# A change to a kernel

A Trainium2 kernel in Tile. Each change is traced through the code before it is run; then its result is given, and at the end why.

## The inputs

From the reference program:

~~~python
D_MODEL = 2048
BATCH = 1
SEQ = 256
DEPTH = 2
N_MIXERS = 4
HEAD_DIM = 128
N_HEADS = D_MODEL // HEAD_DIM
N_KV_HEADS = 4
GROUP = N_HEADS // N_KV_HEADS
INNER = N_HEADS * HEAD_DIM
KV_WIDTH = N_KV_HEADS * HEAD_DIM
IDX_HEADS = 16
IDX_DIM = 64
DSA_TOPK = 256
MOBA_BLOCK = 256
MOBA_TOPK = 3
RET_HEADS = 8
RET_QK_DIM = D_MODEL // RET_HEADS
RET_V_DIM = 2 * RET_QK_DIM
RET_INNER = RET_HEADS * RET_V_DIM
RET_CHUNK = 128
Q_BLOCK = 128
ROPE_THETA = 10000.0
EPS = 1e-6
NEG = -1e30
A_WIDTHS = (INNER, KV_WIDTH, KV_WIDTH, INNER, IDX_HEADS * IDX_DIM, IDX_DIM, IDX_HEADS)
B_WIDTHS = (INNER, KV_WIDTH, KV_WIDTH, INNER)
C_WIDTHS = (RET_HEADS * RET_QK_DIM, RET_HEADS * RET_QK_DIM, RET_INNER, RET_INNER)
D_WIDTHS = (INNER, INNER, INNER, INNER, N_HEADS)
DEPTH_2 = 1
NSA_HEADS = 8
NSA_KV_HEADS = 2
NSA_GROUP = NSA_HEADS // NSA_KV_HEADS
NSA_DIM = NSA_HEADS * HEAD_DIM
NSA_KV_DIM = NSA_KV_HEADS * HEAD_DIM
CMP_BLOCK = 32
CMP_STRIDE = 16
SEL_BLOCK = 64
SEL_TOPK = 16
def setup_inputs(seed=0):
    out = dict(first_inputs(seed))
    for name, value in second_inputs(seed + 1).items():
        if name != "x":
            out[name + "_2"] = value
    return out
def setup_inputs(seed=0):
    import zlib
    import numpy as np
    out = dict(_drawn_inputs(seed))
    spreads = {}
    factors = {'a_norm': 2.769,
     'a_q_norm': 8.0,
     'a_k_norm': 8.0,
     'b_norm': 8.0,
     'b_q_norm': 8.0,
     'b_k_norm': 8.0,
     'norm1_w_2': 17.15,
     'dn_norm_w_2': 60.224,
     'cmp_pe_k_2': 200.0,
     'cmp_pe_v_2': 200.0,
     'norm2_w_2': 31.648,
     'norm_f_w_2': 21.952,
     'cmp_w1_k_2': 14.158,
     'cmp_w2_k_2': 14.779,
     'cmp_w1_v_2': 4.279,
     'cmp_w2_v_2': 3.425}
    for name, (base, spread) in spreads.items():
        noise = np.random.default_rng([zlib.crc32(name.encode()), seed]).standard_normal(out[name].shape)
        drawn = base * np.exp(spread * noise) if base else spread * noise
        out[name] = __import__('jax').numpy.asarray(drawn.astype(out[name].dtype))
    for name, factor in factors.items():
        out[name] = (out[name] * factor).astype(out[name].dtype)
    return out
~~~

## The kernel

This version passes the check below. Parts that the changes do not touch are left out, as marked.

~~~python
import math
from collections import deque
from contextlib import ExitStack
import numpy as np
import concourse.bass as bass
import concourse.tile as tile
from concourse import mybir
from concourse._compat import with_exitstack
F32 = mybir.dt.float32
F32R = mybir.dt.float32r
AF = mybir.ActivationFunctionType
ALU = mybir.AluOpType
AX = mybir.AxisListType
P = 128
T = 256
D = 2048
EPS = 1e-6
NEG = -1e30
SCALE = 128.0 ** -0.5
D_FF = 5632
class Kern:
    def __init__(self, ctx, tc, d, out, stop=None):
        self.tc, self.nc, self.d, self.out, self.stop = tc, tc.nc, d, out, stop
        self.sb = ctx.enter_context(tc.tile_pool(name="sb", bufs=1))
        self.dr = ctx.enter_context(tc.tile_pool(name="dr", bufs=1, space=bass.MemoryType.DRAM))
        self.parked = self.dr.tile([T, D], F32, name="parked")
        self.ps = ctx.enter_context(tc.tile_pool(name="ps", bufs=1, space=bass.MemoryType.PSUM))
        self.bg = {}
        self.rate = {"a": 0.7}
        self.credit = {}
        self.later = []
        self.flip = False
        self.finished = set()
    def w2(self, name, dt=F32):
        return self.sb.tile([P, 512], dt, tag="w2", bufs=28, name=name)
    def ev(self, name, dt=F32):
        return self.sb.tile([P, 512], dt, tag="ev", bufs=8, name=name)
    def slot(self, name, dt=F32):
        self.flip = not self.flip
        return self.sb.tile([P, 2, 512], dt, tag="hi" if self.flip else "lo", bufs=8, name=name)
    def pair(self, name, dt=F32):
        b = self.slot(name, dt)
        return [b[:, 0], b[:, 1]]
    def small(self, n, name):
        if n <= 8:
            return self.sb.tile([P, n], F32, tag="small", bufs=64, name=name)
        return self.sb.tile([P, n], F32, tag="mid", bufs=6, name=name)
    def bank(self, name):
        return self.ps.tile([P, 512], F32, tag="at", bufs=4, name=name)
    def junk(self):
        return self.sb.tile([P, 512], mybir.dt.bfloat16, tag="junk", bufs=1, name="junk")
    def start(self, name, gen, chain="a"):
        self.bg.setdefault(chain, deque()).append((name, gen))
    def defer(self, n, fn):
        self.later.append([n, fn])
    def flush(self, until=lambda: False):
        while self.later and not until():
            self.later.pop(0)[1]()
    def step(self, chain):
        q = self.bg[chain]
        name, gen = q[0]
        try:
            next(gen)
        except StopIteration:
            q.popleft()
            self.finished.add(name)
    def tick(self):
        due = [e for e in self.later if e[0] <= 0]
        self.later = [e for e in self.later if e[0] > 0]
        for e in self.later:
            e[0] -= 1
        for _, fn in due:
            fn()
        for c in list(self.bg):
            if not self.bg[c]:
                continue
            self.credit[c] = self.credit.get(c, 0.0) + self.rate.get(c, 1.0)
            while self.credit[c] >= 1.0 and self.bg[c]:
                self.credit[c] -= 1.0
                self.step(c)
    def need(self, name):
        self.flush()
        while name not in self.finished:
            chain = next(c for c in self.bg if any(n == name for n, _ in self.bg[c]))
            self.step(chain)
            self.flush()
    @staticmethod
    def ready(*conds):
        while not all(c() for c in conds):
            yield
    def gemm(self, xT, W, c0, n, evac, ng=4, split=False, flip=False):
        nc = self.nc
        pt = [self.ps.tile([P, 512], F32, tag="mm", bufs=4, name="mm") for _ in range(2)]
        for g in range(ng):
            self.flush(lambda: len(xT) > g and xT[g] is not None)
            raw = self.sb.tile([P, 4, n], F32, tag="raw", bufs=3, name="raw")
            src = W[g * 512:(g + 1) * 512, c0:c0 + n].rearrange("(c p) n -> p c n", p=P)
            if split and g == 0:
                nc.sync.dma_start(raw[:, :2], src[:, :2])
                nc.sync.dma_start(raw[:, 2:], src[:, 2:])
            else:
                nc.sync.dma_start(raw, src)
            hi, lo = xT[g]
            for h in range(2):
                wh = self.sb.tile([P, 2, n], F32R, tag="wh", bufs=3, name="wh")
                wl = self.sb.tile([P, 2, n], F32R, tag="wl", bufs=3, name="wl")
                nc.scalar.copy(wh, raw[:, 2 * h:2 * h + 2])
                nc.vector.tensor_tensor(wl, raw[:, 2 * h:2 * h + 2], wh.bitcast(F32), ALU.subtract)
                for c in range(2):
                    kc = 2 * h + c
                    first = g == 0 and kc == 0
                    last = g == ng - 1 and kc == 3
                    for m in range(4 if flip else 0):
                        o = pt[m // 2][:, (m % 2) * T:(m % 2 + 1) * T]
                        ms = slice(m * P, (m + 1) * P)
                        nc.tensor.matmul(o, wh[:, c, ms], hi[:, kc], start=first and m % 2 == 0, stop=False)
                        nc.tensor.matmul(o, wh[:, c, ms], lo[:, kc], start=False, stop=False)
                        nc.tensor.matmul(o, wl[:, c, ms], hi[:, kc], start=False, stop=last and m % 2 == 1)
                    for t in range(0 if flip else 2):
                        o = pt[t][:, :n]
                        xh = hi[:, kc, t * P:(t + 1) * P]
                        xl = lo[:, kc, t * P:(t + 1) * P]
                        nc.tensor.matmul(o, xh, wh[:, c], start=first, stop=False)
                        nc.tensor.matmul(o, xh, wl[:, c], start=False, stop=False)
                        nc.tensor.matmul(o, xl, wh[:, c], start=False, stop=last)
                    self.tick()
        for t in range(2):
            evac(t, self.c2(pt[t]) if flip else pt[t][:, :n])
    @staticmethod
    def c2(ap):
        return ap.rearrange("p (c n) -> p c n", c=2)
    def row_of(self, r):
        nc = self.nc
        b = self.bank("row")
        row = self.sb.tile([P, T], F32, tag="row", bufs=2, name="row")
        dg = self.w2("diag")[:, :T]
        for t in range(2):
            ts = slice(t * P, (t + 1) * P)
            nc.vector.tensor_scalar(dg[:, ts], self.ident, r[t], None, ALU.mult)
            nc.tensor.matmul(b[:, ts], self.ones, dg[:, ts], start=True, stop=True)
        nc.scalar.copy(row, b[:, :T])
        return row[:, None, :].to_broadcast([P, 2, T])
    def gemm_by_tile(self, xT, W, c0, n, evac, ng):
        nc = self.nc
        ws = []
        for g in range(ng):
            raw = self.sb.tile([P, 4, n], F32, tag="raw", bufs=3, name="raw")
            nc.sync.dma_start(
                raw, W[g * 512:(g + 1) * 512, c0:c0 + n].rearrange("(c p) n -> p c n", p=P))
            for h in range(2):
                if g == ng - 1 and h == 1:
                    wh = self.sb.tile([P, 2, n], F32R, tag="wh", bufs=3, name="wh")
                    wl = self.sb.tile([P, 2, n], F32R, tag="wl", bufs=3, name="wl")
                else:
                    wh, wl = self.slot("wh2", F32R), self.slot("wl2", F32R)
                nc.scalar.copy(wh, raw[:, 2 * h:2 * h + 2])
                nc.vector.tensor_tensor(wl, raw[:, 2 * h:2 * h + 2], wh.bitcast(F32), ALU.subtract)
                ws.append((wh, wl))
        for t, a, e in ((0, 0, n), (1, 0, n // 2), (1, n // 2, n)):
            o = self.ps.tile([P, 512], F32, tag="mm", bufs=4, name="mm")[:, :e - a]
            ts = slice(t * P, (t + 1) * P)
            for g in range(ng):
                hi, lo = xT[g]
                for c in range(4):
                    wh, wl = (w[:, c % 2, a:e] for w in ws[2 * g + c // 2])
                    nc.tensor.matmul(o, hi[:, c, ts], wh, start=g == 0 and c == 0, stop=False)
                    nc.tensor.matmul(o, hi[:, c, ts], wl, start=False, stop=False)
                    nc.tensor.matmul(o, lo[:, c, ts], wh, start=False,
                                     stop=g == ng - 1 and c == 3)
            evac(t, a, o)
    def new_T(self):
        hi = self.sb.tile([P, 4, T], F32R, tag="hi", bufs=8, name="hi")
        lo = self.sb.tile([P, 4, T], F32R, tag="lo", bufs=8, name="lo")
        return hi, lo
    def to_T(self, src, gain=None, scale=None):
        nc = self.nc
        hi, lo = self.new_T()
        for h in range(2):
            tp = self.bank("tp").rearrange("p (c n) -> p c n", c=2)
            for c in range(2):
                for t in range(2):
                    nc.tensor.transpose(tp[:, c, t * P:(t + 1) * P], src(t, 2 * h + c), self.ident)
            if gain is None:
                sl = slice(2 * h, 2 * h + 2)
                if scale is None:
                    nc.scalar.copy(hi[:, sl], tp)
                    nc.vector.tensor_tensor(lo[:, sl], tp, hi[:, sl].bitcast(F32), ALU.subtract)
                else:
                    nc.scalar.activation(hi[:, sl], tp, AF.Copy, scale=scale)
                    nc.vector.scalar_tensor_tensor(lo[:, sl], tp, scale, hi[:, sl].bitcast(F32),
                                                   ALU.mult, ALU.subtract)
            else:
                for c in range(2):
                    k = 2 * h + c
                    g = gain[:, k:k + 1]
                    nc.scalar.activation(hi[:, k], tp[:, c], AF.Copy, scale=g)
                    nc.vector.scalar_tensor_tensor(lo[:, k], tp[:, c], g, hi[:, k].bitcast(F32),
                                                   ALU.mult, ALU.subtract)
        return hi, lo
    def x_T(self, j, gain):
        return self.to_T(lambda t, c: self.x[t][j][:, c * P:(c + 1) * P],
                         gain=gain[:, 4 * j:4 * j + 4])
    def rsq(self, out, in_, mul, n, eps=EPS):
        g = self.nc.gpsimd
        v = self.small(n, "rsqv")
        g.tensor_scalar(v, in_, mul, eps, ALU.mult, ALU.add)
        g.tensor_tensor(out, v, self.mhalf[:, :n], ALU.pow)
    def square_sum(self, in_, accum, w=512):
        self.nc.scalar.activation(self.junk()[:, :w], in_, AF.Square, accum_out=accum)
    def norm_rstd(self, ss, dst=None):
        if dst is None:
            dst = [[self.small(1, f"rstd{i}{t}") for t in range(2)] for i in range(3)]
        for t in range(2):
            s = self.small(1, "nsum")
            self.nc.vector.tensor_reduce(s, ss[t], AX.X, ALU.add)
            v = dst[0][t]
            self.rsq(v, s, 1.0 / D, 1)
            self.nc.gpsimd.tensor_scalar(dst[1][t], v, 0.5, None, ALU.mult)
            self.nc.gpsimd.tensor_scalar(dst[2][t], v, v, 1.0 / P, ALU.mult, ALU.mult)
        return dst
    def rope4(self, o, x, tC, tS, scal=None, heads=4, hd=128):
        v = self.nc.vector
# ... lines 223 to 228 left out
        if scal is None:
            v.tensor_tensor(o3, x3, Cb, ALU.mult)
        else:
            v.scalar_tensor_tensor(o3, x3, scal, Cb, ALU.mult, ALU.mult)
        for a, b in ((0, half), (half, 0)):
            Sb = tS[:, None, a:a + half].to_broadcast([P, heads, half])
            if scal is None:
                v.tensor_tensor(t3[:, :, a:a + half], x3[:, :, b:b + half], Sb, ALU.mult)
            else:
                v.scalar_tensor_tensor(t3[:, :, a:a + half], x3[:, :, b:b + half], scal, Sb,
                                       ALU.mult, ALU.mult)
        v.tensor_tensor(o, o, t2, ALU.add)
    def trans4(self, src, dst, scale=None, n=4, eng=None):
        nc = self.nc
        b = self.bank("tr")
        for h in range(n):
            nc.tensor.transpose(b[:, h * P:(h + 1) * P], src[:, h * P:(h + 1) * P], self.ident)
        if scale is not None:
            nc.scalar.activation(dst, b[:, :n * P], AF.Copy, scale=scale)
        else:
            nc.scalar.copy(dst, b[:, :n * P])
    def setup(self):
        nc, d, sb = self.nc, self.d, self.sb
        g1 = self.w2("g1")[:, :P]
        nc.sync.dma_start(g1[:16, :], d["a_norm"].rearrange("a (k p) -> (a k) p", p=P))
        self.ident = sb.tile([P, P], F32, name="ident")
        nc.sync.dma_start(self.ident, d["c_ident"])
        self.x = [[self.w2(f"x{t}{j}") for j in range(4)] for t in range(2)]
        self.load_x(0, d["x"][0])
        zero = self.w2("zero")
        nc.vector.memset(zero, 0.0)
        warm = self.bank("warm")
        for _ in range(2):
            nc.tensor.matmul(warm, zero[:, :P], zero, start=True, stop=True)
        self.mhalf = sb.tile([P, 8], F32, name="mhalf")
        nc.vector.memset(self.mhalf, -0.5)
        self.ones = sb.tile([P, P], F32, name="ones")
        nc.vector.memset(self.ones, 1.0)
        self.gT = sb.tile([P, 64], F32, name="gT")
        b = self.bank("gt")
        nc.tensor.transpose(b[:, 0:16], g1[:16, :], self.ident[:16, :16])
        nc.scalar.copy(self.gT[:, 0:16], b[:, 0:16])
    def load_x(self, j, src):
        for t in range(2):
            self.nc.sync.dma_start(self.x[t][j], src[t * P:(t + 1) * P, j * 512:(j + 1) * 512])
    def park_x(self):
        for j in range(4):
            for t in range(2):
                self.nc.gpsimd.dma_start(self.parked[t * P:(t + 1) * P, j * 512:(j + 1) * 512],
                                         self.x[t][j])
    def fetch_x(self):
        self.x = [[self.w2(f"x{t}{j}") for j in range(4)] for t in range(2)]
        for j in range(4):
            self.load_x(j, self.parked)
    def gains(self):
        nc, d = self.nc, self.d
        g1 = self.w2("g1")[:, :P]
        for i, k in enumerate(("b_norm", "norm1_w_2", "norm2_w_2")):
            nc.gpsimd.dma_start(g1[16 * i:16 * i + 16, :], d[k].rearrange("a (k p) -> (a k) p", p=P))
        def post():
            b = self.bank("gt")
            nc.tensor.transpose(b[:, 0:48], g1[:48, :], self.ident[:48, :48])
            nc.vector.tensor_copy(self.gT[:, 16:64], b[:, 0:48])
        self.defer(16, post)
    def gains2(self):
        nc, d, sb = self.nc, self.d, self.sb
# ... lines 295 to 302 left out
        cols = sb.tile([P, 164], F32, name="cols2")
# ... lines 304 to 307 left out
    def tables(self, rope, qn, kn, wait=0):
        nc, sb = self.nc, self.sb
        tabs = sb.tile([P, 2, 2, 2, P], F32, tag="tabs", bufs=1, name="tabs")
        gb = []
        for nm in (qn, kn):
            g = self.w2("gb")[:, :P]
            gb.append(g)
        def load():
            for g, nm in zip(gb, (qn, kn)):
                nc.sync.dma_start(g, self.d[nm].to_broadcast([P, P]))
        self.defer(wait // 2, load)
        def fill():
            for i in range(2):
                for t in range(2):
                    nc.vector.tensor_tensor(tabs[:, i, t, 0], rope[:, t, 0], gb[i], ALU.mult)
                    for a, b in ((0, 64), (64, 0)):
                        nc.vector.tensor_tensor(tabs[:, i, t, 1, a:a + 64], rope[:, t, 1, a:a + 64],
                                                gb[i][:, b:b + 64], ALU.mult)
        self.defer(wait, fill)
        return tabs
    def load_rope(self, name):
        r = self.sb.tile([P, 2, 2, P], F32, tag="rope", bufs=1, name="rope")
        self.nc.gpsimd.dma_start(r, self.d[name])
        return r
    def attn_qprep(self, t, ps, tabs, r, r2, st):
        ssq = self.small(4, "ssq")
        for h in range(4):
# ... lines 335 to 341 left out
        def post():
            self.trans4(q, qT)
            st[t] = (qT, sc)
        self.defer(1, post)
    def pipeline(self, units, stages):
        n = len(stages)
        for i in range(len(units) + n - 1):
            for k in range(n - 1, -1, -1):
                if 0 <= i - k < len(units):
                    stages[k](units[i - k])
            yield
    def attn_group(self, st, kT, v, mask, o):
# ... lines 354 to 357 left out
        def scores(u):
            t, h0, per = u
            qT, sc = st[t]
            S = (t + 1) * P
# ... lines 362 to 374 left out
        def exps(u):
            t, h0, per = u
            S = (t + 1) * P
            for i in range(per):
                nc.scalar.activation(lgs[u][:, i * S:(i + 1) * S], lgs[u][:, i * S:(i + 1) * S],
                                     AF.Exp, bias=nbs[u][:, i:i + 1],
                                     accum_out=sms[t][:, h0 + i:h0 + i + 1])
        def scaled(u):
            t, h0, per = u
            rs = self.small(4, "rs")
            nc.vector.reciprocal(rs[:, :per], sms[t][:, h0:h0 + per])
            lg = lgs[u].rearrange("p (i n) -> p i n", i=per)
            nc.vector.tensor_tensor(lg, lg, rs[:, :per, None].to_broadcast([P, per, (t + 1) * P]),
                                    ALU.mult)
        def flip(u):
            t, h0, per = u
            S = (t + 1) * P
# ... lines 392 to 417 left out
        yield from self.pipeline(units, [scores, exps, scaled, flip, values])
    def kprep(self, t, ps, tabs, r, r2, kTs):
        nc = self.nc
        ssq = self.small(4, "ssk")
# ... lines 422 to 430 left out
        def post():
            b = self.bank("ktr")
            for h in range(4):
                nc.tensor.transpose(b[:, h * P:(h + 1) * P], k[:, h * P:(h + 1) * P], self.ident)
            for i in range(2):
                nc.scalar.copy(kTs[i].rearrange("p (h s) -> p h s", h=2)[:, :, t * P:(t + 1) * P],
                               b.rearrange("p (h s) -> p h s", h=4)[:, 2 * i:2 * i + 2])
        self.defer(1, post)
    def split_into(self, hi, lo, cs, a):
        self.nc.scalar.copy(hi[:, cs], a)
        self.nc.vector.tensor_tensor(lo[:, cs], a, hi[:, cs].bitcast(F32), ALU.subtract)
    def residual_block(self, j, gain, ss, hT, last=False):
        nc = self.nc
        def evac(t, ps):
            xb = self.x[t][j]
            nc.vector.tensor_tensor(xb, ps, xb, ALU.add)
            self.square_sum(xb, ss[t][:, j:j + 1])
            if t == 1:
                self.defer(1, lambda: hT.append(self.x_T(j, gain)))
        return evac
    def attn_layer(self, hT, stats, w_in, w_out, cols, tabs, mask, next_gain):
        nc = self.nc
        r, rh, r2 = stats
        cq, ck, cv, cg = cols
        kTs = [self.w2(f"kT{i}") for i in range(2)]
        vh, vl = ([self.w2(f"v{i}{t}", F32R) for t in range(2)] for i in "hl")
        row = self.row_of(rh)
        self.gemm(hT, w_in, ck, 512, lambda t, ps: self.kprep(t, ps, tabs, r, r2, kTs))
        def evac_v(t, ps):
            nc.scalar.activation(vh[t], ps, AF.Copy, scale=r[t])
            nc.vector.scalar_tensor_tensor(vl[t], ps, r[t], vh[t].bitcast(F32), ALU.mult, ALU.subtract)
        self.gemm(hT, w_in, cv, 512, evac_v)
        os = []
        for g in range(4):
            st = [None, None]
            self.gemm(hT, w_in, cq + 512 * g, 512,
                      lambda t, ps: self.attn_qprep(t, ps, tabs, r, r2, st))
            if g == 0 and mask == "dsa":
                mask = self.dsa_mask
            o = [self.c2(self.ev(f"o{b}")) for b in range(2)]
            os.append(o)
            kT = kTs[g // 2][:, (g % 2) * T:(g % 2 + 1) * T]
            self.start(("attn", id(o)), self.attn_group(
                st, kT, lambda s, i, g=g: (vh, vl)[i][s][:, g * P:(g + 1) * P], mask, o))
        oT = []
        for g in range(4):
            o = os[g]
            def evac(b, ps, o=o):
                if b == 0:
                    self.need(("attn", id(o)))
                    oT.append(self.new_T())
                gt, th = self.c2(self.w2("gt")), self.c2(self.w2("gth"))
                nc.vector.tensor_tensor(gt, ps, row, ALU.mult)
                nc.scalar.activation(th, gt, AF.Tanh)
                nc.vector.scalar_tensor_tensor(th, th, 1.0, gt, ALU.add, ALU.mult)
                nc.vector.tensor_tensor(th, th, o[b], ALU.mult)
                self.split_into(*oT[-1], slice(2 * b, 2 * b + 2), th)
            self.gemm(hT, w_in, cg + 512 * g, 512, evac, flip=True)
        ss = [self.small(4, f"ss{t}") for t in range(2)]
        nT = []
        for j in range(4):
            self.gemm(oT, w_out, 512 * j, 512, self.residual_block(j, next_gain, ss, nT))
        return nT, self.norm_rstd(ss)
    def index_gemm(self, hT, r):
        nc = self.nc
        qi = [[self.w2(f"qi{i}") for i in range(2)] for _ in range(2)]
        misc = [self.sb.tile([P, 80], F32, tag="imisc", bufs=2, name="imisc") for _ in range(2)]
        rope = self.sb.tile([P, 2, 2, 64], F32, tag="rope64", bufs=1, name="rope64")
        def late():
            nc.sync.dma_start(self.causal, self.d["c_causal"])
            nc.sync.dma_start(rope, self.d["c_rope64"])
        self.causal = self.sb.tile([P, 256], F32, name="causal")
        self.defer(16, late)
        for b in range(3):
            def evac(t, ps):
                for dst, lo, hi in ((qi[t][0], 0, 512), (qi[t][1], 512, 1024), (misc[t], 1024, 1104)):
                    a, e = max(lo, b * 368), min(hi, (b + 1) * 368)
                    if a < e:
                        nc.scalar.activation(dst[:, a - lo:e - lo], ps[:, a - b * 368:e - b * 368],
                                             AF.Copy, scale=r[t])
            self.gemm(hT, self.d["a_w_in"][0], 5120 + b * 368, 368, evac, split=b == 0)
        self.dsa_mask = []
        self.start("topk", self.topk(qi, misc, rope))
    def topk(self, qi, misc, rope):
        nc = self.nc
        kiT = self.w2("kiT")[:, :T]
        kd = [self.w2(f"kd{t}")[:, :P] for t in range(2)]
        for t in range(2):
            self.rope4(kd[t][:, :64], misc[t][:, :64], rope[:, t, 0], rope[:, t, 1], heads=1, hd=64)
            nc.vector.tensor_copy(kd[t][:, 64:128], kd[t][:, :64])
            nc.vector.tensor_scalar(misc[t][:, 64:80], misc[t][:, 64:80], 0.25, 0.125,
                                    ALU.mult, ALU.mult)
        yield
# ... lines 524 to 526 left out
        for t in range(2):
            scores.append(self.w2("score")[:, :(t + 1) * P])
        def turn(t, i):
            qr[t, i] = self.w2("qir")
            self.rope4(qr[t, i], qi[t][i], rope[:, t, 0], rope[:, t, 1], heads=8, hd=64)
        def flip(t, i):
            qT[t, i] = self.w2("qiT")
            self.trans4(qr[t, i], qT[t, i])
        def dots(u):
            t, i, pr = u
            S = (t + 1) * P
            b = [self.bank("ib") for _ in range(2)]
            rels[u] = self.w2("rel")
            for e in range(2):
                nc.tensor.matmul(b[e][:, :S], qT[t, i][64 * e:64 * e + 64, pr * P:(pr + 1) * P],
                                 kiT[64 * e:64 * e + 64, :S], start=True, stop=True)
                nc.scalar.activation(rels[u][:, e * T:e * T + S], b[e][:, :S], AF.Relu)
        def weigh(u):
            t, i, pr = u
            S = (t + 1) * P
            for e in range(2):
                h = 8 * i + 2 * pr + e
                nc.vector.scalar_tensor_tensor(scores[t], rels[u][:, e * T:e * T + S],
                                               misc[t][:, 64 + h:65 + h],
                                               scores[t] if h else self.causal[:, 256 - S:],
                                               ALU.mult, ALU.add)
        parts = [(t, i) for t in range(2) for i in range(2)]
# ... lines 554 to 562 left out
        for _ in range(8):
# ... lines 564 to 568 left out
        for t in range(2):
            S = (t + 1) * P
# ... lines 571 to 575 left out
    def dn_small(self, ab):
        nc, d, sb = self.nc, self.d, self.sb
        v = nc.vector
        row = sb.tile([P, 2, 8], F32, name="dnrow")
        nc.gpsimd.dma_start(row[:, 0], d["a_log_2"].to_broadcast([P, 8]))
        nc.gpsimd.dma_start(row[:, 1], d["dt_bias_2"].to_broadcast([P, 8]))
        tl = lambda n: sb.tile([P, 2, 8], F32, tag="dnsm", bufs=12, name=n)
# ... lines 583 to 585 left out
        nc.scalar.activation(u, u, AF.Exp, scale=-1.0)
# ... lines 587 to 595 left out
        self.g = sb.tile([P, 2, 8], F32, name="dng")
        v.scalar_tensor_tensor(self.g, l, -1.0, row[:, 0:1].to_broadcast([P, 2, 8]), ALU.mult, ALU.mult)
        self.beta, self.betah = sb.tile([P, 2, 8], F32, name="beta"), sb.tile([P, 2, 8], F32, name="betah")
# ... lines 599 to 604 left out
        eg = sb.tile([P, 16], F32, name="eg")
        nc.scalar.activation(eg, b[:, 0:16], AF.Exp)
        self.egc, self.edec = eg[:, 0:8], eg[:, 8:16]
    def h4(self, ap):
        return ap.rearrange("p (h d) -> p h d", h=4)
    def bc4(self, ap):
        return ap[:, :, None].to_broadcast([P, 4, P])
    def dn_conv(self, kind, g, raw, st):
        nc, v = self.nc, self.nc.vector
        c0 = {"q": 0, "k": 8, "v": 16}[kind] + 4 * g
        hs = slice(4 * g, 4 * g + 4)
        ys = [self.w2("cv") for _ in range(2)]
        def conv(hh, c):
            ch = c0 + 2 * hh + c
            o, x = ys[hh][:, c * T:(c + 1) * T], raw[hh][:, c]
            nc.scalar.activation(o, x, AF.Copy, scale=self.convw[:, 72 + ch:73 + ch])
            for s in range(1, 4):
                k = (3 - s) * 24 + ch
                v.scalar_tensor_tensor(o[:, s:], x[:, :T - s], self.convw[:, k:k + 1], o[:, s:],
                                       ALU.mult, ALU.add)
        def silu(hh):
            th = self.w2("cth")
            nc.scalar.activation(th, ys[hh], AF.Tanh, scale=0.5)
            v.scalar_tensor_tensor(ys[hh], th, 1.0, ys[hh], ALU.add, ALU.mult)
        def back(t):
            b = self.bank("cvb")
            for h in range(4):
                nc.tensor.transpose(b[:, h * P:(h + 1) * P],
                                    ys[h // 2][:, (h % 2) * T + t * P:(h % 2) * T + (t + 1) * P],
                                    self.ident)
            return b
# ... lines 636 to 684 left out
    def in_pair(self, st, name, t):
        if t == 0:
            st[name, 0], st[name, 1] = self.pair(name)
        return st[name, t]
    def mm4(self, lhs, rhs, name):
        b = self.bank(name)
        for h in range(4):
            s = slice(h * P, (h + 1) * P)
            self.nc.tensor.matmul(b[:, s], lhs[:, s], rhs[:, s], start=True, stop=True)
        return b
    def dn_main(self, g, st, on):
# ... lines 696 to 701 left out
        st32 = lambda n: [self.sb.tile([P, 4, 32], F32, tag="st32", bufs=8, name=n) for _ in ts]
# ... lines 703 to 706 left out
        E = [self.w2("E") for _ in ts]
# ... lines 708 to 714 left out
        LT, AT, Y = [[self.w2(n) for _ in ts] for n in ("LT", "AT", "Y")]
# ... lines 716 to 817 left out
        S = self.w2("S")
        nc.scalar.copy(S, self.mm4(st["kd"], u[0], "SS"))
        yield
        def outp(t):
            b = self.bank("oo")
            for h in range(4):
                s = slice(h * P, (h + 1) * P)
                if t == 1:
                    nc.tensor.matmul(b[:, s], st["qdT"][:, s], S[:, s], start=True, stop=False)
                nc.tensor.matmul(b[:, s], AT[t][:, s], u[t][:, s], start=t == 0, stop=True)
            ss, r = self.small(4, "oss"), self.small(4, "or")
            for h in range(4):
                self.square_sum(b[:, h * P:(h + 1) * P], ss[:, h:h + 1], P)
            self.rsq(r, ss, 1.0 / P, 4)
            v.tensor_tensor(h4(on[t]), h4(b), self.bc4(r), ALU.mult)
# ... lines 833 to 838 left out
    def dn_fin(self, g, on, sz, oT):
        v = self.nc.vector
        for t in range(2):
            v.tensor_tensor(on[t], on[t], sz[t][g], ALU.mult)
        yield
        oT[g] = self.to_T(lambda t, c: on[t][:, c * P:(c + 1) * P], gain=self.dnw)
        yield
    def compress(self, kcT, vcT, kc2, VB):
        nc, d, sb, v = self.nc, self.d, self.sb, self.nc.vector
        yield
        blk = {}
        for kind, src in (("k", kcT), ("v", vcT)):
# ... lines 851 to 898 left out
        xT = self.w2("hxT")[:, :64]
# ... lines 900 to 922 left out
    def nsa_group(self, hk, qT, kT, vs, vw, kc2, VB, gate, oT):
# ... lines 924 to 942 left out
        def cprobs(t):
            c3 = cs[t].rearrange("p (h c) -> p h c", h=4)
            s = self.small(4, "csum")
            v.tensor_reduce(s, c3, AX.X, ALU.add)
            v.reciprocal(s, s)
            v.scalar_tensor_tensor(s, s, self.c_any[:, t:t + 1], gs[t][:, :, 0], ALU.mult, ALU.mult)
            v.tensor_tensor(c3, c3, s[:, :, None].to_broadcast([P, 4, 16]), ALU.mult)
        def cflip(t):
            tb = self.bank("ct")
            nc.tensor.transpose(tb[:64, :P], cs[t], self.ident)
            cT[t] = self.w2("cT")[:, :P]
            nc.scalar.copy(cT[t][:64], tb[:64, :P])
        def scores(u):
            t, h0, per = u
            S = (t + 1) * P
# ... lines 958 to 970 left out
        def exps(u):
            t, h0, per = u
            S = (t + 1) * P
            sm = sms[u] = self.small(4, "nsm")
            for k in range(2 * per):
                nc.scalar.activation(lgs[u][:, k * S:(k + 1) * S], lgs[u][:, k * S:(k + 1) * S], AF.Exp,
                                     bias=nbs[u][:, k:k + 1], accum_out=sm[:, k:k + 1])
        def probs(u):
            t, h0, per = u
            S = (t + 1) * P
            sm = sms[u]
            v.reciprocal(sm[:, :2 * per], sm[:, :2 * per])
            s3 = sm[:, :2 * per].rearrange("p (h b) -> p h b", b=2)
            v.tensor_tensor(s3, s3, gs[t][:, h0:h0 + per, 1:3], ALU.mult)
            for k in range(2 * per):
                v.tensor_scalar(lgs[u][:, k * S:(k + 1) * S], lgs[u][:, k * S:(k + 1) * S],
                                sm[:, k:k + 1], None, ALU.mult)
        def flip(u):
            t, h0, per = u
            if h0 % 2 == 0:
                pTs[t, h0] = [self.slot("npT", F32R) for _ in range(2)]
            tb = self.bank("npt")
            for k in range(4):
                nc.tensor.transpose(tb[:, k * P:(k + 1) * P], lgs[u][:, k * P:(k + 1) * P], self.ident)
            b = tb.rearrange("p (i n) -> p i n", i=per)
            hi, lo = (x[:, h0 % 2:h0 % 2 + per, :512 // per] for x in pTs[t, h0 // 2 * 2])
            nc.scalar.copy(hi, b)
            v.tensor_tensor(lo, b, hi.bitcast(F32), ALU.subtract)
# ... lines 999 to 1024 left out
        dst = self.new_T()
# ... lines 1026 to 1028 left out
    def second(self, hT, stats):
        nc, d, sb, v = self.nc, self.d, self.sb, self.nc.vector
        r, rh, _ = stats
        W = d["w_in_2"][0]
        rope = self.load_rope("c_rope2")
# ... lines 1034 to 1036 left out
        cd = sb.tile([P, 128 * 4 + 8 + 32 + 2], F32, tag="tabs", bufs=1, name="dnc")
# ... lines 1038 to 1045 left out
        ab = sb.tile([P, 2, 16], F32, name="ab")
        def z_part(t, ps, z0):
            n = ps.shape[1]
            g = z0 // 512
            o = sz[t][g][:, z0 - 512 * g:z0 - 512 * g + n]
            nc.scalar.activation(o, ps, AF.Tanh, scale=rh[t])
            v.scalar_tensor_tensor(o, ps, rh[t], o, ALU.mult, ALU.mult)
            v.scalar_tensor_tensor(o, ps, rh[t], o, ALU.mult, ALU.add)
        def ab_evac(t, ps):
            nc.scalar.activation(ab[:, t], ps[:, 248:264], AF.Copy, scale=r[t])
            z_part(t, ps[:, :248], 776)
            if t == 1:
                self.dn_small(ab)
# ... lines 1059 to 1062 left out
        def vpart(vt, t, cs, ps):
            hi, lo = (x[t][:, cs] for x in vt)
            nc.scalar.activation(hi, ps, AF.Copy, scale=r[t])
            v.scalar_tensor_tensor(lo, ps, r[t], hi.bitcast(F32), ALU.mult, ALU.subtract)
        gate = [sb.tile([P, 24], F32, name=f"nsag{t}") for t in range(2)]
        def kpart(t, ps, dsts):
            k = self.w2("k2")[:, :T]
            self.rope4(k, ps, rope[:, t, 0], rope[:, t, 1], scal=r[t], heads=2)
            self.defer(1, lambda: self.tr2(k, dsts, t))
        def evac_c(t, ps):
            kpart(t, ps[:, :T], [kcT[:, h * T:(h + 1) * T] for h in range(2)])
            vv = self.w2("vcr")[:, :T]
            nc.scalar.activation(vv, ps[:, T:], AF.Copy, scale=r[t])
            self.defer(1, lambda: self.tr2(vv, [vcT[:, h * T:(h + 1) * T] for h in range(2)], t))
        def evac_s(t, ps):
            kpart(t, ps[:, :T], [kTs[h][:, 0:T] for h in range(2)])
            vpart(vs, t, slice(0, T), ps[:, T:])
        def evac_w1(t, ps):
            kpart(t, ps[:, :T], [kTs[h][:, T:2 * T] for h in range(2)])
            vpart(vw, t, slice(0, 12), ps[:, T:T + 12])
        def evac_w2(t, ps):
            vpart(vw, t, slice(12, T), ps[:, 0:244])
            nc.scalar.activation(gate[t], ps[:, 244:268], AF.Tanh, scale=rh[t])
            v.tensor_scalar(gate[t], gate[t], 1.0, 0.5, ALU.add, ALU.mult)
        self.gemm(hT, W, 1024, 512, evac_c)
        kc2 = sb.tile([P, 2, 16], F32, name="kc2")
        VB = [self.w2(f"VB{h}") for h in range(2)]
# ... lines 1090 to 1096 left out
            def evac_q(t, ps, qT=qT):
                q, dst = self.w2("q2"), self.w2(f"q2T{t}")
                self.rope4(q, ps, rope[:, t, 0], rope[:, t, 1], scal=r[t])
                def post():
                    self.trans4(q, dst)
                    qT[t] = dst
                self.defer(1, post)
# ... lines 1104 to 1120 left out
        def mgate(m, ps):
            v.tensor_tensor(m, ps, rowh, ALU.mult)
            nc.scalar.activation(m, m, AF.Tanh)
# ... lines 1124 to 1139 left out
        for j in range(4):
            m = [self.c2(self.w2(f"mn{b}")) for b in range(2)]
            self.gemm(hT, W, 6696 + 2048 + 512 * j, 512, lambda b, ps: mgate(m[b], ps), flip=True)
            def evac(b, ps, m=m, j=j):
                if b == 0:
                    mT.append(self.new_T())
                v.scalar_tensor_tensor(m[b], m[b], 1.0, ps, ALU.add, ALU.mult)
                v.tensor_tensor(m[b], m[b], md[j][b], ALU.add)
                hi, lo = (x[:, 2 * b:2 * b + 2] for x in mT[j])
                nc.scalar.activation(hi, m[b], AF.Copy, scale=0.5)
                v.scalar_tensor_tensor(lo, m[b], 0.5, hi.bitcast(F32), ALU.mult, ALU.subtract)
# ... lines 1151 to 1157 left out
        return h2, self.norm_rstd(ss)
    def tr2(self, src, dsts, t):
        nc = self.nc
        b = self.bank("tr2")
        for h in range(2):
            nc.tensor.transpose(b[:, h * P:(h + 1) * P], src[:, h * P:(h + 1) * P], self.ident)
        for h in range(2):
            nc.scalar.copy(dsts[h][:, t * P:(t + 1) * P], b[:, h * P:(h + 1) * P])
    def ffn(self, h2, stats):
        nc, d, v = self.nc, self.d, self.nc.vector
        r, _, _ = stats
# ... lines 1169 to 1173 left out
        for p0, p1 in ((0, 4), (4, 8), (8, 11)):
# ... lines 1175 to 1177 left out
                def evac_g(b, ps):
                    v.tensor_tensor(s[b], ps, row, ALU.mult)
                    nc.scalar.activation(s[b], s[b], AF.Silu)
# ... lines 1181 to 1183 left out
                def evac_u(b, ps):
                    u = self.c2(self.w2("up"))
                    v.tensor_tensor(u, ps, row, ALU.mult)
                    v.tensor_tensor(u, u, s[b], ALU.mult)
                    self.split_into(hi, lo, slice(2 * b, 2 * b + 2), u)
# ... lines 1189 to 1191 left out
            for j in range(3 if tail else 4):
                def evac(t, ps, j=j):
                    xb = self.x[t][j]
                    v.tensor_tensor(xb, ps, xb, ALU.add)
                    if tail:
                        self.square_sum(xb, ss[t][:, j:j + 1])
                        v.tensor_tensor(xb, xb, gb[j], ALU.mult)
                self.gemm(aT, Wd, 512 * j, 512, evac, ng=p1 - p0)
        part = [self.small(1, f"part{t}") for t in range(2)]
        for t in range(2):
            nc.vector.tensor_reduce(part[t], ss[t][:, :3], AX.X, ALU.add)
            v.tensor_scalar(part[t], part[t], 1.0 / D, EPS, ALU.mult, ALU.add)
        def evac_l(t, a, ps):
# ... lines 1205 to 1218 left out
            for j in (3, 0, 2, 1):
# ... lines 1220 to 1222 left out
                elif j < 2:
                    nc.scalar.activation(xb, xb, AF.Copy, scale=r)
                (nc.scalar if t and j < 2 else nc.sync).dma_start(
                    self.out[0, t * P:(t + 1) * P, j * 512:(j + 1) * 512], xb)
        self.gemm_by_tile(aT, Wd, 1536, 512, evac_l, 3)
    def dump_x(self):
        for t in range(2):
            for j in range(4):
                self.nc.sync.dma_start(self.out[0, t * P:(t + 1) * P, j * 512:(j + 1) * 512],
                                       self.x[t][j])
    def run(self):
        nc, d = self.nc, self.d
        self.setup()
        ss = [self.small(4, f"ss{t}") for t in range(2)]
        hT = []
        def first(j):
            hT.append(self.x_T(j, self.gT))
        first(0)
        for j in range(1, 4):
            self.defer(4 * j - 4, lambda j=j: self.load_x(j, d["x"][0]))
            self.defer(4 * j - 3, lambda j=j: first(j))
        stats = [self.small(1, f"st{i}") for i in range(6)]
        stats = (stats[0:2], stats[2:4], stats[4:6])
        def norm():
            for j in range(4):
                for t in range(2):
                    self.square_sum(self.x[t][j], ss[t][:, j:j + 1])
            self.norm_rstd(ss, stats)
        self.defer(14, norm)
        rope = self.sb.tile([P, 2, 2, P], F32, tag="rope", bufs=1, name="rope")
        self.defer(17, lambda: nc.sync.dma_start(rope, d["c_ropeA"]))
        self.defer(18, self.gains)
        tabs = self.tables(rope, "a_q_norm", "a_k_norm", 28)
        self.index_gemm(hT, stats[0])
        hT, stats = self.attn_layer(hT, stats, d["a_w_in"][0], d["a_w_out"][0],
                                    (0, 2048, 2560, 3072), tabs, "dsa", self.gT[:, 16:32])
        if self.stop == "A":
            return self.dump_x()
        tabs = self.tables(rope, "b_q_norm", "b_k_norm")
        hT, stats = self.attn_layer(hT, stats, d["b_w_in"][0], d["b_w_out"][0],
                                    (0, 2048, 2560, 3072), tabs,
                                    [self.causal[:, 128:], self.causal], self.gT[:, 32:48])
        if self.stop == "B":
            return self.dump_x()
        h2, stats = self.second(hT, stats)
        if self.stop == "X2":
            return self.dump_x()
        self.ffn(h2, stats)
_INS = ['x', 'a_norm', 'a_w_in', 'a_q_norm', 'a_k_norm', 'a_w_out', 'b_norm', 'b_w_in', 'b_q_norm',
# ... lines 1272 to 1275 left out
def constants():
# ... lines 1277 to 1281 left out
    c["c_causal"] = m
    def rope(inv, d):
        ang = (np.arange(T, dtype=np.float32)[:, None] * inv[None, :]).astype(np.float64)
        cos, sin = np.cos(ang).astype(np.float32), np.sin(ang).astype(np.float32)
        tab = np.stack([np.concatenate([cos, cos], 1), np.concatenate([-sin, sin], 1)], 1)
        return np.ascontiguousarray(tab.reshape(2, P, 2, d).transpose(1, 0, 2, 3))
    def inv(d):
        return (10000.0 ** (-np.arange(0, d, 2) / d)).astype(np.float32)
    c["c_ropeA"] = rope(inv(128), 128)
    c["c_rope64"] = rope(inv(64), 64)
    c["c_rope2"] = rope(np.float32(1) / (10000.0 ** (np.arange(0, 128, 2) / 128)).astype(np.float32), 128)
    i, j = q[:, None], q[None, :]
    up = (i <= j)
# ... lines 1295 to 1313 left out
        anyv.append(ok.any(1, keepdims=True))
# ... lines 1315 to 1318 left out
def tile_forward(ctx: ExitStack, tc: tile.TileContext, d, out, stop=None):
    Kern(ctx, tc, d, out, stop).run()
def kernel(**inputs):
# ... lines 1322 to 1327 left out
    for name, a in given.items():
        arrays[f"in_{name}_dram"] = a
        d[name] = nc.dram_tensor(f"in_{name}_dram", a.shape, mybir.dt.from_np(a.dtype),
                                 kind="ExternalInput").ap()
    out = nc.dram_tensor("out_0_dram", (1, T, D), F32, kind="ExternalOutput").ap()
# ... lines 1333 to 1337 left out
~~~

## The check

Each version is built for the chip and then run in the instruction-level simulator with its race detector on. The run must end, and the outputs must be finite and agree with the reference within bounds. A version can fail by a data race, a semaphore race, a deadlock, NaN or inf, wrong values, a read of memory that it has not written, or a refusal by the build. The simulator fills memory that was never written with NaN and refuses most reads of bytes that still belong to an earlier tile. Tile gives a tile its slot at its first write; tiles of one tag take their slots in the order in which the code first writes them, while other ready work may be reordered; a deadlock over slots is found when the kernel is built.

## Change 1, to the kernel above

~~~diff
--- before.py
+++ after.py
@@ -126,6 +126,47 @@
                     self.tick()
         for t in range(2):
             evac(t, self.c2(pt[t]) if flip else pt[t][:, :n])
+    def gemm_first(self, xT, W, c0, n, nb, evac):
+        nc = self.nc
+        pts = []
+        for b in range(nb):
+            if b < 2:
+                pts.append([self.ps.tile([P, 512], F32, tag="mm", bufs=4, name="mm") for _ in range(2)])
+            else:
+                pts.append([self.bank("mm2") for _ in range(2)])
+        for g in range(4):
+            self.flush(lambda: len(xT) > g)
+            hi, lo = xT[g]
+            for b in range(nb):
+                raw = self.sb.tile([P, 4, n], F32, tag="raw", bufs=3, name="raw")
+                ca = c0 + b * n
+                src = W[g * 512:(g + 1) * 512, ca:ca + n].rearrange("(c p) n -> p c n", p=P)
+                for h in range(2):
+                    if g == 0 and b == 0:
+                        nc.sync.dma_start(raw[:, 2 * h:2 * h + 2], src[:, 2 * h:2 * h + 2])
+                    elif h == 0:
+                        nc.sync.dma_start(raw, src)
+                for h in range(2):
+                    wh = self.sb.tile([P, 2, n], F32R, tag="wh", bufs=3, name="wh")
+                    wl = self.sb.tile([P, 2, n], F32R, tag="wl", bufs=3, name="wl")
+                    with self.tc.issue_after(self.pin):
+                        nc.scalar.copy(wh, raw[:, 2 * h:2 * h + 2])
+                    nc.vector.tensor_tensor(wl, raw[:, 2 * h:2 * h + 2], wh.bitcast(F32), ALU.subtract)
+                    for c in range(2):
+                        kc = 2 * h + c
+                        first = g == 0 and kc == 0
+                        last = g == 3 and kc == 3
+                        for t in range(2):
+                            o = pts[b][t][:, :n]
+                            xh = hi[:, kc, t * P:(t + 1) * P]
+                            xl = lo[:, kc, t * P:(t + 1) * P]
+                            nc.tensor.matmul(o, xh, wh[:, c], start=first, stop=False)
+                            nc.tensor.matmul(o, xl, wh[:, c], start=False, stop=False)
+                            nc.tensor.matmul(o, xh, wl[:, c], start=False, stop=last)
+                        self.tick()
+                if g == 3:
+                    for t in range(2):
+                        evac(b, t, pts[b][t][:, :n])
     @staticmethod
     def c2(ap):
         return ap.rearrange("p (c n) -> p c n", c=2)
@@ -172,7 +213,7 @@
         hi = self.sb.tile([P, 4, T], F32R, tag="hi", bufs=8, name="hi")
         lo = self.sb.tile([P, 4, T], F32R, tag="lo", bufs=8, name="lo")
         return hi, lo
-    def to_T(self, src, gain=None, scale=None):
+    def to_T(self, src, gain=None, scale=None, pin=False):
         nc = self.nc
         hi, lo = self.new_T()
         for h in range(2):
@@ -193,13 +234,15 @@
                 for c in range(2):
                     k = 2 * h + c
                     g = gain[:, k:k + 1]
-                    nc.scalar.activation(hi[:, k], tp[:, c], AF.Copy, scale=g)
+                    i = nc.scalar.activation(hi[:, k], tp[:, c], AF.Copy, scale=g)
+                    if pin and h == 0:
+                        self.pin = i.ins
                     nc.vector.scalar_tensor_tensor(lo[:, k], tp[:, c], g, hi[:, k].bitcast(F32),
                                                    ALU.mult, ALU.subtract)
         return hi, lo
-    def x_T(self, j, gain):
+    def x_T(self, j, gain, pin=False):
         return self.to_T(lambda t, c: self.x[t][j][:, c * P:(c + 1) * P],
-                         gain=gain[:, 4 * j:4 * j + 4])
+                         gain=gain[:, 4 * j:4 * j + 4], pin=pin)
     def rsq(self, out, in_, mul, n, eps=EPS):
         g = self.nc.gpsimd
         v = self.small(n, "rsqv")
@@ -267,7 +310,7 @@
         self.gT = sb.tile([P, 64], F32, name="gT")
         b = self.bank("gt")
         nc.tensor.transpose(b[:, 0:16], g1[:16, :], self.ident[:16, :16])
-        nc.scalar.copy(self.gT[:, 0:16], b[:, 0:16])
+        self.pin = nc.scalar.copy(self.gT[:, 0:16], b[:, 0:16]).ins
     def load_x(self, j, src):
         for t in range(2):
             self.nc.sync.dma_start(self.x[t][j], src[t * P:(t + 1) * P, j * 512:(j + 1) * 512])
@@ -500,15 +543,14 @@
             nc.sync.dma_start(self.causal, self.d["c_causal"])
             nc.sync.dma_start(rope, self.d["c_rope64"])
         self.causal = self.sb.tile([P, 256], F32, name="causal")
-        self.defer(16, late)
-        for b in range(3):
-            def evac(t, ps):
-                for dst, lo, hi in ((qi[t][0], 0, 512), (qi[t][1], 512, 1024), (misc[t], 1024, 1104)):
-                    a, e = max(lo, b * 368), min(hi, (b + 1) * 368)
-                    if a < e:
-                        nc.scalar.activation(dst[:, a - lo:e - lo], ps[:, a - b * 368:e - b * 368],
-                                             AF.Copy, scale=r[t])
-            self.gemm(hT, self.d["a_w_in"][0], 5120 + b * 368, 368, evac, split=b == 0)
+        self.defer(38, late)
+        def evac(b, t, ps):
+            for dst, lo, hi in ((qi[t][0], 0, 512), (qi[t][1], 512, 1024), (misc[t], 1024, 1104)):
+                a, e = max(lo, b * 368), min(hi, (b + 1) * 368)
+                if a < e:
+                    nc.scalar.activation(dst[:, a - lo:e - lo], ps[:, a - b * 368:e - b * 368],
+                                         AF.Copy, scale=r[t])
+        self.gemm_first(hT, self.d["a_w_in"][0], 5120, 368, 3, evac)
         self.dsa_mask = []
         self.start("topk", self.topk(qi, misc, rope))
     def topk(self, qi, misc, rope):
@@ -1236,11 +1278,11 @@
         ss = [self.small(4, f"ss{t}") for t in range(2)]
         hT = []
         def first(j):
-            hT.append(self.x_T(j, self.gT))
+            hT.append(self.x_T(j, self.gT, pin=j == 0))
         first(0)
         for j in range(1, 4):
-            self.defer(4 * j - 4, lambda j=j: self.load_x(j, d["x"][0]))
-            self.defer(4 * j - 3, lambda j=j: first(j))
+            self.defer(12 * j - 7, lambda j=j: self.load_x(j, d["x"][0]))
+            self.defer(12 * j - 3, lambda j=j: first(j))
         stats = [self.small(1, f"st{i}") for i in range(6)]
         stats = (stats[0:2], stats[2:4], stats[4:6])
         def norm():
@@ -1248,11 +1290,11 @@
                 for t in range(2):
                     self.square_sum(self.x[t][j], ss[t][:, j:j + 1])
             self.norm_rstd(ss, stats)
-        self.defer(14, norm)
+        self.defer(40, norm)
         rope = self.sb.tile([P, 2, 2, P], F32, tag="rope", bufs=1, name="rope")
-        self.defer(17, lambda: nc.sync.dma_start(rope, d["c_ropeA"]))
-        self.defer(18, self.gains)
-        tabs = self.tables(rope, "a_q_norm", "a_k_norm", 28)
+        self.defer(41, lambda: nc.sync.dma_start(rope, d["c_ropeA"]))
+        self.defer(42, self.gains)
+        tabs = self.tables(rope, "a_q_norm", "a_k_norm", 52)
         self.index_gemm(hT, stats[0])
         hT, stats = self.attn_layer(hT, stats, d["a_w_in"][0], d["a_w_out"][0],
                                     (0, 2048, 2560, 3072), tabs, "dsa", self.gT[:, 16:32])
~~~

### Trace

1. The diff, in order.
 - `gemm_first` is new. It uses two `mm` banks for each of b = 0 and 1, two `at` banks (`mm2`) for b = 2, tags `raw`, `wh` and `wl`, an `issue_after` block, one tick per kc, and evacuates inside g == 3.
 - `to_T` and `x_T` take `pin` and store `i.ins` in `self.pin`.
 - `setup` sets `self.pin` from the `gT` copy.
 - `index_gemm` moves `late` from 16 to 38. The evac becomes `evac(b, t, ps)`, and one `gemm_first` call replaces three `gemm` calls.
 - `run` moves `load_x` to 12j-7, `first(j)` to 12j-3, norm 14→40, rope 17→41, gains 18→42, tables 28→52.

2. PSUM space. Tags `mm` and `at` have 4 buffers of one bank each, which is 8 banks of 2 KiB and matches the 8 banks the Trainium skill's PSUM page gives. The new function takes pts[0] and pts[1] = 4 `mm` banks and pts[2] = 2 `at` banks. Can the long-lived pair starve the transposes? The order of first writes on `at` is warm, gt, tp, tp (from `first(0)`), mm2, mm2, then tp pairs for j = 1, 2, 3. The first four are read out and released by work already issued. Two `at` slots remain for each tp pair, and each tp is emptied by the ScalarE and VectorE lines right after it. No other `bank(` call runs inside the 48 ticks on the printed lines: `topk` starts after `gemm_first` returns, and the `post` of `gains` is deferred a further 16. The slots suffice.

3. Accumulation flags. For each b and t, `first = g == 0 and kc == 0` sets start once on the bank, and `last` sets stop on the `xh, wl` matmul at g = 3, kc = 3. Six groups are open at once, in six different banks. The skill's PSUM page says that one `first_mm` clears only the bank containing its output, so no group clears another's bits. Swapping the second and third products changes only the rounding order. The width 368 fits in 512 columns.

4. Operands and weight buffers. `raw` is [P, 4, 368]. For g = 0, b = 0 two DMAs fill slices 0:2 and 2:4; otherwise h == 0 fills all of it. Every byte is written before `scalar.copy(wh, ...)`. The tags keep bufs=3, and each `wh`/`wl` is consumed by the matmuls of its own h, so a rotation finds earlier tiles finished. Inputs and dtypes match those of `gemm`.

5. The pin. `self.pin` is set in `setup` before use, then replaced in `first(0)` at h == 0, c = 0 and c = 1, leaving the c = 1 activation. `first(0)` runs before `index_gemm`. The edges make later ScalarE copies follow an earlier ScalarE instruction. Can this cycle? The pinned activation needs the x DMA, ident, gT and a tp bank, and none of these depends on `wh`. No cycle follows.

6. Tick arithmetic. `tick` collects entries with `e[0] <= 0`, then decrements the rest. An entry deferred by n before any tick has value n-(k-1) at tick k, so it runs at tick n+1. No tick occurs before `gemm_first`, since `setup` and `first(0)` call none. Each (g, b) makes 4 ticks: g = 0 covers 1–12, g = 1 covers 13–24, g = 2 covers 25–36, g = 3 covers 37–48.

7. Is `xT[g]` present at each g?
 - `load_x(1)` is deferred 5 and runs at tick 6; `first(1)` is deferred 9 and runs at tick 10, before g = 1.
 - `load_x(2)` runs at 18 and `first(2)` at 22, before g = 2.
 - `load_x(3)` runs at 30 and `first(3)` at 34, before g = 3.
 The flush condition `len(xT) > g` is therefore true at once each time, and flush pops nothing early. Each x tile is written by its load before its transposes read it.

8. Who writes `r[t]` before the evac reads it? `index_gemm(hT, stats[0])` passes r = the two `small(1, "st0")`, `"st1"` tiles. Their only printed writer before this use is `norm_rstd(ss, stats)`, through `v = dst[0][t]` and `self.rsq(v, s, ...)`, called in `norm`. `self.defer(40, norm)` runs at tick 41 by step 6.

9. The first evac. In g = 3, b = 0 the ticks are 37, 38, 39 and 40. After the h loop comes `if g == 3: for t in range(2): evac(b, t, pts[b][t][:, :n])`, still inside the b loop. At b = 0 this stands after tick 40 and before tick 41, which belongs to b = 1, h = 0, c = 0. At tick 40 the norm entry holds 40-39 = 1, so it is not due and becomes 0. The evac for b = 0 then emits `nc.scalar.activation(dst[:, 0:368], ps[:, 0:368], AF.Copy, scale=r[t])` for both t, with `norm` not yet emitted. Could a flush have brought it forward? The one flush in g = 3 is at its top, and `len(xT)` is 4 there, so it stops at once. `need` is not called in this span.

10. Does dependency tracking repair it? The semaphores follow the order in which code records accesses: a read recorded before the write gains no wait on that write, only the later write waits on the read. The read therefore meets a `st0`/`st1` tile with no earlier write, on every schedule. In the earlier code norm was deferred 14, ran at tick 15, and the first evac followed tick 16, so the ordering held there. For b = 1 (after tick 44) and b = 2 (after tick 48) the norm is already emitted and the reads are sound.

11. Remaining deferrals. `late` runs at tick 39; `topk`, the printed reader of rope64, starts after the GEMM. The rope DMA runs at tick 42, and table fill at tick 53, after its gain load at tick 27. The next 16-tick GEMM ends at tick 64, so its `kprep` evac comes after the fill. `gains` runs at tick 43, with its post 16 ticks later, long before `self.gT[:, 16:32]` is read. `row_of(rh)` follows tick 48, so norm has written it. These close. Bodies of `kprep` and `topk` are partly left out, and nothing rests on them.

12. Weighing. The slots, flags and pin close on printed lines. The scale read in the first evac is one tick ahead of its writer and does not depend on scheduling. The expected first failure is a read of a per-partition scalar that nothing has written; if the read were allowed through, the fill is NaN and would spread through `qi`. A builder refusal of the unwritten tile is a lesser possibility.

Verdict before the run: it reads memory that it has not written, or goes out of bounds (chance of passing: 4 in 100).

### Result

The version read memory that it had not written, or went out of bounds.

~~~text
RuntimeError: Attempt to read data for sbuf tensor st0_113 (id: 24) accessed memory that's uninitialized
~~~

## Trying a fix

Step 9 found this fault: `st0_113` in the message is the `st0` tile read as `scale=r[t]` after tick 40, while `self.defer(40, norm)` writes it at tick 41. `norm` must be emitted after tick 30 and by tick 40; a deferral of 39 moves it least.

~~~diff
--- before.py
+++ after.py
@@ -1291,5 +1291,5 @@
                     self.square_sum(self.x[t][j], ss[t][:, j:j + 1])
             self.norm_rstd(ss, stats)
-        self.defer(40, norm)
+        self.defer(39, norm)
         rope = self.sb.tile([P, 2, 2, P], F32, tag="rope", bufs=1, name="rope")
         self.defer(41, lambda: nc.sync.dma_start(rope, d["c_ropeA"]))
~~~

`norm` now runs in tick 40, after `load_x(3)` at tick 30 and before the evacuation of b = 0, so both `st0` and `st1` have a recorded writer. It takes no PSUM bank and adds no tile. The other deferrals keep their ticks, and the readers of `rh` come after tick 48. The remaining risk is a second fault that the early stop hid, such as a race further on; the printed lines show none. Chance of passing: 92 in 100.

The patched version passed the check.

The run reported no read without an earlier writer, and no hidden fault followed in this check; it was not run on a chip. The patch cures the fault and gives up one tick of the delay of `norm`; the printed code shows no second place to mend. "must be emitted after tick 30" is too strict: by the printed order a deferral of 29, which was not run, would also do, since `load_x(3)` stands earlier in `self.later` and runs first within tick 30.

## Why change 1 failed

Dependencies follow the order in which accesses are recorded, so a read emitted before the only write has nothing to wait for. The order here comes from the code's tick count, and the runs bear it out.

A chip would have no order from write to read either, so the first 368 columns of `qi[t][0]` would be scaled by stale bytes. Whether the final output changes depends on left-out `topk` lines.

The trace in hindsight. The forecast was right, and step 9 decided it. Recounted, that and the ticks of steps 6 and 7 hold. Step 2 is false in "The first four are read out": `warm` has no reader; it is only written by two matmuls. Step 11 is false in "its post 16 ticks later": `self.defer(16, post)` made at tick 43 runs at tick 60, which is 17 later; `self.gT[:, 16:32]` is still read after that. The pass of the patched version settles the doubts about bank slots, the pin edge and the remaining deferrals for this checker. The named second possibility, a builder refusal, did not occur. Parts of the bodies of `kprep` and `topk` were left out, and the verdict did not rest on them.

To carry over. When a loop is reordered and delayed work is retimed by tick counts, count the tick at which each deferred writer is emitted and the tick after which its first reader is emitted, including evacuations that now happen before the loop ends.
